# A change to a kernel

A Trainium2 kernel in raw Bass. Each change is traced through the code before it is run; then its result is given, and at the end why.

## The inputs

From the reference program:

~~~python
D_MODEL = 1024
BATCH = 1
SEQ = 256
DEPTH = 2
GRID_W = 64
CTX_LEN = 256
N_MIXERS = 3
ADA_CHUNKS = 6
NORM_EPS = 1e-6
CONV_KERNEL = 31
DA_HEAD_DIM = 64
DA_HEADS = D_MODEL // (2 * DA_HEAD_DIM)
DA_Q_BLOCK = 128
ROPE_THETA = 10000.0
ROPE_FREQS = DA_HEAD_DIM // 4
GDN_DK = 128
GDN_DV = 128
GDN_HEADS = D_MODEL // GDN_DK
GDN_SHORT_CONV = 5
GDN_CHUNK = 64
GDN_QK_W = GDN_HEADS * GDN_DK
GDN_V_W = GDN_HEADS * GDN_DV
GDN_CONV_CH = 2 * GDN_QK_W + GDN_V_W
GDN_IN_W = GDN_CONV_CH + GDN_V_W + 4 * GDN_HEADS
N_EXPERTS = 16
N_GROUPS = 4
GROUP_SIZE = N_EXPERTS // N_GROUPS
TOP_K = 2
D_EXPERT = 512
kernel_name = 'hybrid_conv_diffattn_gdn_moe_dit'
~~~

The reference program's inputs, by name, type and shape:

~~~text
x: float32 [1, 256, 1024]
c: float32 [1, 1024]
ctx: float32 [1, 256, 1024]
c_ctx: float32 [1024]
ada_w: float32 [2, 1024, 6144]
ada_b: float32 [2, 6144]
norm_mix_g: float32 [2, 1024]
norm_ffn_g: float32 [2, 1024]
final_norm_g: float32 [1024]
conv_pw1_w: float32 [1, 1024, 2048]
conv_pw1_b: float32 [1, 2048]
conv_dw_w: float32 [1, 31, 1024]
conv_dw_b: float32 [1, 1024]
conv_ln_g: float32 [1, 1024]
conv_ln_b: float32 [1, 1024]
conv_pw2_w: float32 [1, 1024, 1024]
conv_pw2_b: float32 [1, 1024]
diff_w_qkv: float32 [1, 1024, 3072]
diff_lambda: float32 [1, 4, 64]
diff_subln_g: float32 [1, 128]
diff_w_o: float32 [1, 1024, 1024]
gdn_w_in: float32 [0, 1024, 4128]
gdn_conv_w: float32 [0, 5, 3072]
gdn_a_log: float32 [0, 2, 8]
gdn_dt_bias: float32 [0, 2, 8]
gdn_norm_g: float32 [0, 128]
gdn_w_o: float32 [0, 1024, 1024]
router_w: float32 [1024, 16]
router_b: float32 [16]
moe_w_gate: float32 [2, 16, 1024, 512]
moe_w_up: float32 [2, 16, 1024, 512]
moe_w_down: float32 [2, 16, 512, 1024]
~~~

## The kernel

This version passes the check below. Parts that the changes do not touch are left out, as marked.

~~~python
from contextlib import ExitStack
import math
import numpy as np
import concourse.bass as bass
from concourse import mybir
F32 = mybir.dt.float32
I32 = mybir.dt.int32
U32 = mybir.dt.uint32
ALU = mybir.AluOpType
ACT = mybir.ActivationFunctionType
AX = mybir.AxisListType
P = 128
D = 1024
KC = D // P
SEQ, CTX = 256, 256
NTOK = SEQ + CTX
NT = NTOK // P
DEPTH = 2
# ... lines 19 to 23 left out
HEADS = 8
HD = 64
E = 16
GROUPS = 4
GS = E // GROUPS
FE = 512
FC = FE // P
# ... lines 31 to 40 left out
QW = 32
# ... lines 42 to 47 left out
C_PASS = C_GKEY + NT * GROUPS
C_EXP = C_PASS + OVER * E
# ... lines 50 to 60 stand in the diff
          (("pw1", 0, 0), 2), (("pw1", 0, 2), 3)]
         + [(REST[0], 4), (REST[1], 5), (REST[2], 6), (("pw1", 0, 1), 0), (("pw1", 0, 3), 1)]
         + [(key, (4, 5, 6)[n % 3]) for n, key in enumerate(REST) if n >= 3]
         + [(("pw2", 0, 0), 2), (("pw2", 0, 1), 3)])
SEQ_B = [(("qkv", 0, n), slot) for n, slot in zip((0, 2, 4, 1, 3, 5), (0, 1, 4, 5, 2, 3))] + [(("wo", 0, 0), 0), (("wo", 0, 1), 1)]
SETS = [((0, 1, 4), (5, 2, 3)), ((4, 5, 2), (3, 0, 1))]
FILL = [range(n, n + 2) for n in range(4, 12, 2)] + [range(n, n + 3) for n in range(12, 24, 3)]
UNITS = 2 * HEADS
PLAN = []
# ... lines 70 to 87 stand in the diff
        PLACE[_key] = (_slot, len(_held[_slot]), _held[_slot][-1] if _held[_slot] else None)
        _held[_slot].append(_key)
    for _b in range(2):
        for _k in range(3):
            _slot = SETS[_l][_b][_k]
            PLACE[("moe", _l, _b, _k)] = (_slot, len(_held[_slot]), _held[_slot][-1])
# ... lines 94 to 124 left out
def build(nc, a, out):
    with ExitStack() as ctx:
        def sb(name, shape, dt=F32):
            return ctx.enter_context(nc.sbuf_tensor(name, shape, dt))
# ... lines 129 to 131 left out
        X = sb("X", [P, KC, NTOK])
        H = sb("H", [P, KC, NTOK])
        UB = sb("UB", [P, KC * 2 * UW])
        V = sb("V", [P, KC * NTOK])
# ... lines 136 to 148 left out
        R = sb("R", [P, NTOK])
# ... lines 150 to 163 left out
        t1 = sb("t1", [P, 12, NT])
        wk = sb("wk", [P, 2, NT])
# ... lines 166 to 171 stand in the diff
        ovI = sb("ovI", [P, 3, 8], I32)
        novI = sb("novI", [P, 1], I32)
        zrow = sb("zrow", [P, D])
        ps = ctx.enter_context(nc.psum_tensor("ps", [P, 8, 512], F32))
# ... lines 176 to 180 left out
        hrow = UB[:, 0:2 * D].rearrange("p (b d) -> p b d", b=2)
        hT = UB[:, 2 * D:4 * D].rearrange("p (b d) -> p b d", b=2)
        yrow = V[:, 0:2 * D].rearrange("p (b d) -> p b d", b=2)
        eg = V[:, 2 * D:2 * D + FE]
        ea = V[:, 2 * D + FE:2 * D + 2 * FE]
        eaT = V[:, 3 * D:3 * D + FE]
# ... lines 187 to 194 left out
        Hs = nc.dram_tensor("token_rows", (2 * NTOK + P, D), F32, kind="Internal").ap()
        Ys = nc.dram_tensor("expert_rows", (2 * NTOK + P, D), F32, kind="Internal").ap()
        def C(at, n=P):
            return cst[:, at:at + n]
        ident, mean, head_mean, ones, before, rot = (C(k) for k in (C_ID, C_MEAN, C_HEAD, C_ONE, C_BEFORE, C_ROT))
# ... lines 200 to 223 left out
        n_sq, n_ms, n_hr, n_h = sem("n_sq"), sem("n_ms"), sem("n_hr"), sem("n_h")
        NORM = {k: i for i, k in enumerate(("mix0", "ffn0", "mix1", "ffn1", "fin"))}
        def chunk_done(eng, s, name, k):
            eng.wait_ge(s, NORM[name] * KC + k + 1)
        class Moe:
            def __init__(self, l):
                def s(k):
                    return sem(f"m{l}_{k}")
                self.route_p, self.route_c, self.route_t, self.score_r, self.pair_r, self.rank_p = (
                    s(k) for k in ("route_p", "route_c", "route_t", "score_r", "pair_r", "rank_p"))
                self.slot_r, self.over_r = s("slot_r"), s("over_r")
# ... lines 235 to 243 stand in the diff
                self.y_in = [s("y_in0"), s("y_in1")][0:l and 1 or 2]
                self.w1_r = s("w1_r")
                self.mix_r, self.mix_t, self.mix_x = (s(k) for k in ("mix_r", "mix_t", "mix_x"))
        moes = [Moe(l) for l in range(DEPTH)]
        VECS = 9
        TL = [NT, SEQ // P]
        T0 = [0, CTX // P]
# ... lines 251 to 259 left out
        def landed(eng, key):
            eng.wait_ge(w_in[PLACE[key][0]], 16 * (PLACE[key][1] + 1))
        last_read = {}
# ... lines 263 to 265 left out
        last_read[("pw1", 0, 0)] = last_read[("pw1", 0, 2)] = (pw1_p, KC)
        last_read[("pw1", 0, 1)] = last_read[("pw1", 0, 3)] = (pw1_p, 2 * KC)
        last_read[("pw2", 0, 0)], last_read[("pw2", 0, 1)] = (pw2_p, KC // 2), (pw2_p, KC)
        for n in range(2):
            for q in range(3):
                last_read[("qkv", 0, 2 * q + n)] = (prod_p, 12 * n + 4 * (q + 1))
# ... lines 272 to 283 stand in the diff
            is_k, g = divmod(r % 8, 4)
            h = 4 * (r // 8) + g
            return K[:, h, CTX:NTOK] if is_k else Q[:, h, :]
        def gate_tile(s):
            return ring[:, s, :].rearrange("p (j n) -> p j n", j=KC)
        def down_tile(s):
            return ring[:, s, :].rearrange("p (j n) -> p j n", j=FC)
        block = ctx.enter_context(nc.Block())
        @block.sync
# ... lines 293 to 299 stand in the diff
                    sp.wait_ge(x_t, KC)
                kind, l, m = key
                sp.dma_start(piece(key), piece_src(kind, l, m)).then_inc(w_in[PLACE[key][0]], 16)
# ... lines 303 to 306 left out
            def experts(l):
                m = moes[l]
                for b in range(2):
                    for k, src in enumerate(expert_srcs(l, b)):
                        free(("moe", l, b, k))
                        slot = SETS[l][b][k]
                        sp.dma_start(ring[:, slot, :], src).then_inc(w_in[slot], 16)
                M = TM[l]
                sp.wait_ge(m.slot_r, 1)
                for b in range(2):
                    r = sp.value_load(offI[0:1, b:b + 1], min_val=0, max_val=2 * NTOK)
# ... lines 318 to 338 stand in the diff
                    with sp.Fori(0, n_over) as j:
                        e = sp.value_load(ovI[0:1, 0, bass.ds(j, 1)], min_val=0, max_val=E - 1)
                        step_done(sp, m, j, "free")
                        for k, src in enumerate(expert_srcs(l, e)):
                            sp.dma_start(ring[:, SETS[l][0][k], :], src).then_inc(m.o_w, 16)
                    sp.wait_ge(m.end, 1)
                with sp.Else():
                    sp.nop()
            sp.dma_start(Wt[:, 0:2, :], a["ctx"][0].rearrange("(t p) d -> p t d", p=P)).then_inc(x_in, 16)
            sp.dma_start(Wt[:, 2:4, :], a["x"][0].rearrange("(t p) d -> p t d", p=P)).then_inc(x_in, 16)
            sp.wait_ge(cst_in, 16)
            sp.wait_ge(vecA_in, 64)
# ... lines 351 to 357 stand in the diff
            for t in range(2):
                sp.dma_start(out[0, t * P:(t + 1) * P, :], Wt[:, t, :]).then_inc(out_w, 16)
            sp.wait_ge(out_w, 32)
        @block.gpsimd
        def _(pool):
            pool.memset(UB[:, :], 0.0).then_inc(pad_z, 1)
            pool.wait_ge(ada_t, DEPTH * ADA_PC)
            pool.memset(zrow[:, :], 0.0).then_inc(pad_z, 1)
            pool.wait_ge(pad_z, 2)
            for rows in (Hs, Ys):
# ... lines 368 to 374 stand in the diff
                    for k in range(2):
                        pool.indirect_dma_start(
                            Hs[:, :], bass.IndirectOffsetOnAxis(ap=slot[:, k * NT + t:k * NT + t + 1].bitcast(U32), axis=0),
                            Wt[:, t, :], None).then_inc(m.scat, 16)
                if l == 0:
                    pool.wait_ge(hs_pad, 32)
# ... lines 381 to 414 stand in the diff
                for t in range(T):
                    for k, dst in enumerate((Wt, Ht)):
                        pool.indirect_dma_start(
                            dst[:, t, :], None, Ys[:, :],
                            bass.IndirectOffsetOnAxis(ap=slot[:, k * NT + t:k * NT + t + 1].bitcast(U32), axis=0)
                        ).then_inc(m.y_in[t // 2], 16)
# ... lines 421 to 423 left out
        def _(pe):
            def turn(out, in_, n=P):
                return pe.transpose(out, in_, ident[0:n, 0:n])
            def ada_rows(g):
                key = ("ada", g // ADA_PC, g % ADA_PC)
# ... lines 429 to 445 left out
            def norm(name, sq, c0, bank):
                for k in range(KC):
                    chunk_done(pe, n_sq, name, k)
                    mm = pe.matmul(ps[:, bank, c0:NTOK], mean, sq[:, k, c0:NTOK], start=(k == 0), stop=(k == KC - 1))
# ... lines 450 to 456 stand in the diff
                    chunk_done(pe, n_h, f"ffn{l}", k)
                    q, r = k % QUADS, k // QUADS
                    mm = pe.matmul(ps[q * QW:(q + 1) * QW, 3, c0:NTOK], rw[:, k, :], H[:, k, c0:NTOK],
                                   start=(r == 0), stop=(r == KC // QUADS - 1))
                mm.then_inc(m.route_p, 1)
                for t in range(T):
# ... lines 463 to 481 left out
                def rows_turned(b, s):
                    hv = hrow[:, b, :].rearrange("p (n j) -> p j n", j=KC)
                    for k in range(KC):
                        mm = turn(ps[:, 5 + k // 4, (k % 4) * P:(k % 4 + 1) * P], hv[:, k, :])
# ... lines 486 to 558 stand in the diff
                    with pe.Fori(0, n_over) as j:
                        pe.wait_ge(m.o_in, j * 16 + 16)
# ... lines 561 to 575 stand in the diff
                pe.nop().then_inc(m.end, 1)
                for g in range(KC * T // 2):
                    st, k = g // KC + t0 // 2, g % KC
# ... lines 579 to 610 left out
            for j in range(KC):
                if j >= 2:
                    pe.wait_ge(pw1_g, j - 1)
                for h in (1, 0):
                    key = ("pw1", 0, 2 * h + j // 4)
# ... lines 616 to 637 left out
            for j in range(KC):
                key = ("pw2", 0, j // 4)
# ... lines 640 to 642 left out
                for k in range(KC):
                    if j == 0:
                        pe.wait_ge(ln_s, k + 1)
                    mm = pe.matmul(ps[:, 4 + j % 4, :], piece(key)[:, k, (j % 4) * P:(j % 4 + 1) * P], H[:, k, :],
                                   start=(k == 0), stop=(k == KC - 1))
                mm.then_inc(pw2_p, 1)
# ... lines 649 to 655 stand in the diff
                key = ("qkv", 0, 2 * q + n)
                landed(pe, key)
                bank = (6, 5)[i % 2] if n == 0 else 6
# ... lines 659 to 664 stand in the diff
                    else:
                        c0 = 0 if q else CTX
                        mm = pe.matmul(ps[:, bank, c0:NTOK], piece(key)[:, k, g * P:(g + 1) * P], H[:, k, c0:NTOK],
                                       start=(k == 0), stop=(k == KC - 1))
                mm.then_inc(prod_p, 1)
            def rotate(r):
# ... lines 671 to 675 left out
            def scores(u):
# ... lines 677 to 684 left out
            def weights(u):
# ... lines 686 to 691 left out
            def values(h):
# ... lines 693 to 698 left out
                    mm = pe.matmul(ps[:, 5, 0:SEQ], Wt[:, k, h * P:(h + 1) * P], aT[h % 2][:, k, :],
                                   start=(k == 0), stop=(k == NT - 1))
# ... lines 701 to 707 stand in the diff
            pe.wait_ge(o_n, HEADS // 2)
            for j in range(KC):
                key = ("wo", 0, j // 4)
                landed(pe, key)
# ... lines 712 to 728 left out
        def _(act):
            def rows(dst, src, n):
                act.dma_start(dst, src.rearrange("(r p) -> r p", p=P) if n > 1 else src).then_inc(
                    vecA_in if dst.tensor.name == rowsA.name else vec_in, 16)
# ... lines 733 to 753 left out
            act.activation(sc[:, :, 0], colA[:, A_CC:A_CC + KC], ACT.Silu).then_inc(c_silu, 1)
            act.activation(sc[:, :, 1], colA[:, A_C:A_C + KC], ACT.Silu).then_inc(c_silu, 1)
            def ada_rows_copy(g):
# ... lines 757 to 759 left out
                act.copy(adaR[:, g % 2, :], ps[:, g % 2, :]).then_inc(ada_r, 1)
            def ada_copy(g):
                l, n = divmod(g, ADA_PC)
                act.wait_ge(ada_t, g + 1)
                act.copy(mod[l][:, 4 * n:4 * n + 4, :].rearrange("p a b -> p (a b)"), ps[:, 7, 0:8]).then_inc(ada_c, 1)
            def squares(c0, ready):
                for k in range(KC):
                    act.wait_ge(*ready(k))
                    act.activation(Vt[:, k, c0:NTOK], X[:, k, c0:NTOK], ACT.Square).then_inc(n_sq, 1)
            def take_root(name, bank, c0):
# ... lines 770 to 773 left out
                act.activation(R[:, c0:NTOK], ps[:, bank, c0:NTOK], ACT.Sqrt, bias=epsc[:, 0:1]).then_inc(root, 1)
            def modulate(name, l, which, c0):
                for k in range(KC):
                    chunk_done(act, n_hr, name, k)
                    for st in range(c0 // CTX, 2):
                        v = H[:, k, st * CTX:(st + 1) * CTX]
                        i = act.activation(v, v, ACT.Identity, bias=mod[l][:, (3 * which) * KC + k, st:st + 1],
                                           scale=modA[:, which, k, st:st + 1])
# ... lines 782 to 788 stand in the diff
                    if g == 2:
                        act.wait_ge(m.route_t, 1)
                        act.activation(score[:, 0:T, :].rearrange("p t e -> p (t e)"), ps[:, 2, 0:T * E],
# ... lines 792 to 824 stand in the diff
                    act.wait_ge(m.y_in[t // 2], 64)
                    act.mul(Wt[:, t, :], Wt[:, t, :], wk[:, 0, t:t + 1]).then_inc(m.w1_r, 1)
            for k in range(KC):
                act.wait_ge(x_t, k + 1)
                act.copy(X[:, k, :], ps[:, 4 + k % 4, :]).then_inc(x_c, 1)
# ... lines 830 to 879 left out
            def product_copy(i):
                n, r = divmod(i, 12)
                q, g = divmod(r, 4)
                bank = (6, 5)[i % 2] if n == 0 else 6
# ... lines 884 to 906 left out
            parts = {"product": product_copy, "scores": exponentials, "weights": turned_copy}
# ... lines 908 to 922 left out
            for g in range(4):
                act.wait_ge(fin_t, g + 1)
                act.copy(Wt[:, g // 2, (g % 2) * 512:(g % 2 + 1) * 512], ps[:, 4 + g, :]).then_inc(fin_c, 1)
        @block.vector
        def _(v):
            count = [0]
            def link(i):
                count[0] += 1
                i.then_inc(dve, 1)
                v.wait_ge(dve, count[0])
# ... lines 933 to 937 left out
            def norm(name, c0):
                rstd(name, c0)
                for k in range(KC):
                    v.tensor_tensor(H[:, k, c0:NTOK], X[:, k, c0:NTOK], R[:, c0:NTOK], ALU.mult).then_inc(n_hr, 1)
            def bias_mods(l, a0, a1):
                link(v.tensor_tensor(mod[l][:, a0:a1, :], mod[l][:, a0:a1, :],
                                     colA[:, A_ADA + l * MODC + a0:A_ADA + l * MODC + a1].unsqueeze(2).to_broadcast([P, a1 - a0, 2]), ALU.add))
            def gain(l, which):
                at = (B_FFN if which else B_MIX) + l * KC
                return v.scalar_tensor_tensor(modA[:, which, :, :], mod[l][:, (3 * which + 1) * KC:(3 * which + 2) * KC, :],
# ... lines 948 to 954 stand in the diff
                def per_tok(x):
                    return x.unsqueeze(2).to_broadcast([P, T, E])
                def tok(n):
                    return t1[:, n, 0:T]
                ekey = cst[:, C_EKEY:C_EKEY + T * E].rearrange("p (t e) -> p t e", t=T)
# ... lines 960 to 990 left out
                for k in range(2):
# ... lines 992 to 998 left out
                    if k == 0:
                        link(v.scalar_tensor_tensor(te(msel), one, -3.0 * BIG, te(msel), ALU.mult, ALU.add))
                v.tensor_tensor(pair[:, 1, 0:T, :], te(tA), te(tB), ALU.add)
                v.tensor_tensor(pair[:, 0, 0:T, :], oh[:, 0, 0:T, :], oh[:, 1, 0:T, :], ALU.add).then_inc(m.pair_r, 1)
                v.wait_ge(m.rank_p, 1)
                def sums(q):
# ... lines 1005 to 1010 stand in the diff
                for t in range(1, T):
                    link(v.tensor_tensor(tB[:, t, :], before_t, sums(0)[:, t - 1, :], ALU.add))
                    before_t = tB[:, t, :]
                link(v.tensor_tensor(te(tB), te(tB), sums(2), ALU.add))
                mine = ov[:, :, :].rearrange("p a b -> p (a b)")[:, 0:2 * T * E].rearrange("p (k t e) -> p k t e", k=2, t=T)
# ... lines 1016 to 1023 left out
                v.tensor_copy(offI[:, :], ints[:, 0, :]).then_inc(m.slot_r, 1)
                for k in range(2):
                    link(v.tensor_tensor(te(sel), te(score), oh[:, k, 0:T, :], ALU.mult))
                    link(v.tensor_reduce(tok(4 + k), te(sel), AX.X, ALU.add))
                link(v.tensor_tensor(tok(6), tok(4), tok(5), ALU.add))
# ... lines 1029 to 1035 stand in the diff
                    link(v.scalar_tensor_tensor(tA[:, 0, :], num, float(k * M), tA[:, 0, :], ALU.is_gt, ALU.add))
                link(v.tensor_copy(cum[:, 0, 8:8 + E], tA[:, 0, :]))
# ... lines 1038 to 1064 left out
                v.nop().then_inc(m.over_r, 1)
# ... lines 1066 to 1069 left out
                def rows(b, i):
                    for h in range(2):
                        v.wait_ge(m.h_t, i * 4 + (2 * b + h + 1))
                        c = rows_copy(b, h)
                    c.then_inc(m.h_c, 1)
                def turned(b, i):
# ... lines 1076 to 1120 stand in the diff
                    v.wait_ge(m.y_in[t // 2], 64)
                    v.wait_ge(m.w1_r, t + 1)
                    v.scalar_tensor_tensor(Wt[:, t, :], Ht[:, t, :], wk[:, 1, t:t + 1], Wt[:, t, :],
                                           ALU.mult, ALU.add).then_inc(m.mix_r, 1)
                for g in range(KC * T // 2):
# ... lines 1126 to 1128 left out
                    v.scalar_tensor_tensor(X[:, k, cs], ps[:, 4 + g % 4, 0:CTX], mod[l][:, 5 * KC + k, st:st + 1],
                                           X[:, k, cs], ALU.mult, ALU.add).then_inc(m.mix_x, 1)
# ... lines 1131 to 1145 left out
            for j0 in range(0, KC, 2):
                for j in (j0, j0 + 1):
                    v.wait_ge(pw1_p, 2 * j + 2)
                    v.wait_ge(pw1_s, j + 1)
                    v.scalar_tensor_tensor(U[:, j, :, PAD:PAD + SEQ],
# ... lines 1151 to 1153 left out
                                           ALU.add, ALU.mult).then_inc(pw1_g, 1)
# ... lines 1155 to 1175 left out
            v.tensor_tensor(gb2[:, :, :], mod[0][:, 2 * KC:3 * KC, :],
                            colB[:, B_PW2:B_PW2 + KC].unsqueeze(2).to_broadcast([P, KC, 2]), ALU.mult).then_inc(modA_r, 1)
# ... lines 1178 to 1183 left out
            for k in range(KC):
                v.tensor_tensor(Vt[:, k, :], Vt[:, k, :], R[:, :], ALU.mult).then_inc(lnz, 1)
            for j in range(KC):
                v.wait_ge(pw2_t, j + 1)
                v.tensor_tensor(X[:, j, :], X[:, j, :], sg[:, j % 2, :], ALU.add).then_inc(pw2_x, 1)
# ... lines 1189 to 1194 left out
            v.wait_ge(moes[0].mix_x, 2 * KC)
# ... lines 1196 to 1200 left out
            v.nop().then_inc(lam_s, 1)
            link(v.tensor_scalar(subg[:, :], colB[:, B_SUB:B_SUB + 1], 1.0 - LAM_INIT, None, ALU.mult))
            cos, sin = cst[:, C_COS:C_COS + SEQ], cst[:, C_SIN:C_SIN + SEQ]
            def rotary(r):
                t = rotated(r)
                part = R[:, (r % 2) * SEQ:(r % 2 + 1) * SEQ]
# ... lines 1207 to 1211 left out
                v.tensor_tensor(t, t, part, ALU.add).then_inc(rot_r, 1)
# ... lines 1213 to 1215 left out
            def maxima(u):
                b = u % 2
                for c in range(2):
# ... lines 1219 to 1222 left out
                    v.tensor_scalar(sm[:, b, c, 0:1], sm[:, b, c, 2:3], -SCALE, None, ALU.mult).then_inc(s_m, 1)
            def combine(u):
# ... lines 1225 to 1227 left out
                link(v.tensor_tensor(sm[:, b, 1, 3:4], sm[:, b, 1, 3:4], lamt[:, 5:6], ALU.mult))
                link(v.tensor_scalar(pr[:, b, 0, :], pr[:, b, 0, :], sm[:, b, 0, 3:4], None, ALU.mult))
                v.scalar_tensor_tensor(pr[:, b, 0, :], pr[:, b, 1, :], sm[:, b, 1, 3:4], pr[:, b, 0, :],
                                       ALU.mult, ALU.add).then_inc(s_a, 1)
# ... lines 1232 to 1238 stand in the diff
            for g in range(HEADS // 2):
                v.wait_ge(root, ROOTS["heads"] + g)
# ... lines 1241 to 1245 left out
                v.scalar_tensor_tensor(o, o, subg[:, 0:1], r, ALU.mult, ALU.mult).then_inc(o_n, 1)
            for j in range(KC):
                v.wait_ge(wo_p, j + 1)
                v.scalar_tensor_tensor(X[:, j, CTX:NTOK], ps[:, 4 + j % 4, CTX:NTOK], mod[1][:, 2 * KC + j, 1:2],
                                       X[:, j, CTX:NTOK], ALU.mult, ALU.add).then_inc(wo_x, 1)
# ... lines 1251 to 1253 left out
            v.wait_ge(moes[1].mix_x, KC)
            rstd("fin", CTX)
            for k in range(KC):
                v.scalar_tensor_tensor(H[:, k, CTX:NTOK], X[:, k, CTX:NTOK], colB[:, B_FIN + k:B_FIN + k + 1],
                                       R[:, CTX:NTOK], ALU.mult, ALU.mult).then_inc(n_h, 1)
# ... lines 1259 to 1278 left out
~~~

## The check

Each version is built for the chip and then run in the instruction-level simulator with its race detector on. The run must end, and the outputs must be finite and agree with the reference within bounds. A version can fail by a data race, a semaphore race, a deadlock, NaN or inf, wrong values, a read of memory that it has not written, or a refusal by the build. The simulator fills memory that was never written with NaN and refuses most reads of bytes that still belong to an earlier tile. The race detector takes semaphore waits and drains, with what follows from them, as order. Queue order serves between TensorE's matmuls and transposes, except in the row-tile case below; on another engine it does not order a compute instruction's write after an earlier compute instruction's read, whatever the distance. It also counts as data races, when nothing orders them, two engines on one PSUM bank and 32-partition quadrant, reads included; two matmuls from different row tiles of one tiling mode into one bank and quadrant; and two Pool instructions in which different Q7 cores both read or both write the same 16 partitions, the cores being counted from each operand's start partition. A wait on an engine's compute instruction covers its earlier compute instructions. Most reads of SBUF or PSUM bytes last written under another tensor's name are refused, padding included.

## Change 1, to the kernel above

~~~diff
--- before.py
+++ after.py
@@ -50,11 +50,12 @@
 C_SEL = C_EXP + OVER * E
 C_SELE = C_SEL + 2
 C_END = C_SELE + E
-STEPS = ("free", "turned", "rows", "gate", "silu", "up", "act", "act_turned", "act_rows", "down", "out")
+STEPS = ("free", "turned", "rows", "gate_up", "silu", "act", "act_turned", "act_rows", "down", "out")
 A_ADA, A_C, A_CC, A_PW1 = 0, DEPTH * MODC, DEPTH * MODC + KC, DEPTH * MODC + 2 * KC
 B_MIX, B_FFN, B_FIN, B_DWB, B_LNG, B_LNB, B_PW2, B_SUB = 0, 16, 32, 40, 48, 56, 64, 72
 B_ROWS = 73
 TM = [P, P // 2]
+MH = P // 2
 ADA_PC = ADA * D // FE
 REST = [("ada", 0, n) for n in range(4, ADA_PC)] + [("ada", 1, n) for n in range(ADA_PC)]
 SEQ_A = ([(("ada", 0, 0), 4), (("ada", 0, 1), 5), (("ada", 0, 2), 0), (("ada", 0, 3), 1),
@@ -70,18 +71,20 @@
 for _i in range(12):
     PLAN += [("product", _i)] + ([("rotate", _i - 1)] if 1 <= _i <= 8 else [])
 _next = 12
-for _u in range(UNITS + 1):
+for _u in range(UNITS + 3):
     if _u < UNITS:
         PLAN.append(("scores", _u))
+    if _u >= 4 and _u % 2 == 0:
+        PLAN.append(("values", (_u - 3) // 2))
+    if 2 <= _u < UNITS + 2:
+        PLAN.append(("weights", _u - 2))
     for _ in range((2 - _u % 2) if _u < UNITS // 2 else 0):
         PLAN.append(("product", _next))
         if 13 <= _next <= 20:
             PLAN.append(("rotate", _next - 5))
         _next += 1
-    if _u >= 1:
-        PLAN.append(("weights", _u - 1))
-        if _u % 2 == 0:
-            PLAN.append(("values", _u // 2 - 1))
+    if 1 <= _u <= UNITS:
+        PLAN.append(("combine", _u - 1))
 PLACE, _held = {}, [[] for _ in range(RING + 1)]
 for _l, _seq in enumerate((SEQ_A, SEQ_B)):
     for _key, _slot in _seq:
@@ -166,6 +169,7 @@
         slot = sb("slot", [P, 2 * NT], I32)
         ints = sb("ints", [P, 2, 24])
         offI = sb("offI", [P, 24], I32)
+        numI = sb("numI", [P, E], I32)
         cum = sb("cum", [P, 2, 8 + E])
         ov = sb("ov", [P, 4, OVER * E])
         ovf = sb("ovf", [P, 2, 8])
@@ -235,9 +239,9 @@
                 self.rows_t, self.rows_c, self.scat = s("rows_t"), s("rows_c"), s("scat")
                 self.h_in = [s("h_in0"), s("h_in1")]
                 self.h_t, self.h_c = s("h_t"), s("h_c")
-                self.gate_p, self.gate_s, self.up_p, self.act_r = (s(k) for k in ("gate_p", "gate_s", "up_p", "act_r"))
+                self.gate_p, self.gate_s, self.act_r, self.down_p, self.y_c = (
+                    [s(f"{k}{h}") for h in range(TM[l] // MH)] for k in ("gate_p", "gate_s", "act_r", "down_p", "y_c"))
                 self.act_t, self.act_c = s("act_t"), s("act_c")
-                self.down_p, self.y0_c, self.y1_c = s("down_p"), s("y0_c"), s("y1_c")
                 self.y_out, self.y_free = s("y_out"), s("y_free")
                 self.end = s("end")
                 self.o_step, self.o_in, self.o_w, self.o_out = (s(k) for k in ("o_step", "o_in", "o_w", "o_out"))
@@ -272,12 +276,34 @@
             last_read[("wo", 0, n)] = (wo_p, KC // 2 * (n + 1))
         for l in range(DEPTH):
             for b in range(2):
-                last_read[("moe", l, b, 0)] = (moes[l].gate_p, E - 1 + b)
-                last_read[("moe", l, b, 1)] = (moes[l].up_p, E - 1 + b)
-                last_read[("moe", l, b, 2)] = (moes[l].down_p, 2 * (E - 1 + b))
+                for k, products in enumerate((moes[l].gate_p, moes[l].gate_p, moes[l].down_p)):
+                    last_read[("moe", l, b, k)] = (products, E - 1 + b)
         def expert_landed(eng, l, b, k, i):
             slot, n, _ = PLACE[("moe", l, b, k)]
             eng.wait_ge(w_in[slot], i * 16 + 16 * (n + 1))
+        def gate_out(h):
+            return ps[0:MH, h, :]
+        def up_out(h):
+            return ps[MH:P, h, :]
+        def acts(x, h):
+            return x[h * MH:(h + 1) * MH, :]
+        def down_out(h):
+            return ps[:, 3 + h, :]
+        def y_part(b, h):
+            return yrow[:, b, h * 512:(h + 1) * 512]
+        def write_rows(pool, b, h, r, s):
+            for c in range(2):
+                pool.dma_start(Ys[bass.ds(r + h * MH, MH), c * 512:(c + 1) * 512],
+                               y_part(b, h)[c * MH:(c + 1) * MH, :]).then_inc(s, 16)
+        def with_half(eng, h, e, run, skip):
+            if h == 0:
+                run()
+                return
+            n = eng.value_load(numI[0:1, bass.ds(e, 1)], min_val=0, max_val=2 * NTOK)
+            with eng.If(n > MH):
+                run()
+            with eng.Else():
+                skip()
         def step_done(eng, m, j, step):
             eng.wait_ge(m.o_step, j * len(STEPS) + (STEPS.index(step) + 1))
         def rotated(r):
@@ -293,7 +319,9 @@
         def _(sp):
             def free(key):
                 if PLACE[key][2] is not None:
-                    sp.wait_ge(*last_read[PLACE[key][2]])
+                    sems, n = last_read[PLACE[key][2]]
+                    for s in sems if isinstance(sems, list) else [sems]:
+                        sp.wait_ge(s, n)
             def load(key):
                 free(key)
                 if PLACE[key][0] == RING and PLACE[key][1] == 0:
@@ -318,21 +346,25 @@
                     sp.wait_ge(m.scat, 32 * TL[l])
                     sp.wait_ge(hs_pad, 32)
                     sp.dma_start(hrow[0:M, b, :], Hs[bass.ds(r, M), :]).then_inc(m.h_in[b], 16)
+                r = sp.value_load(offI[0:1, 2:3], min_val=0, max_val=2 * NTOK)
+                sp.wait_ge(m.h_t, 2)
+                sp.dma_start(hrow[0:M, 0, :], Hs[bass.ds(r, M), :]).then_inc(m.h_in[0], 16)
                 with sp.Fori(0, E // 2 - 1) as i:
                     for b in range(2):
                         for k, src in enumerate(expert_srcs(l, i * 2 + (2 + b))):
                             if k == 0:
-                                r = sp.value_load(offI[0:1, bass.ds(i * 2 + (b + 2), 1)], min_val=0, max_val=2 * NTOK)
+                                for s in m.gate_p:
+                                    sp.wait_ge(s, i * 2 + (b + 1))
+                            elif k == 2:
+                                r = sp.value_load(offI[0:1, bass.ds(i * 2 + (b + 3), 1)], min_val=0, max_val=2 * NTOK)
                                 sp.wait_ge(m.scat, 32 * TL[l])
-                                sp.wait_ge(m.h_t, i * 4 + (2 * b + 2))
-                                sp.dma_start(hrow[0:M, b, :], Hs[bass.ds(r, M), :]).then_inc(m.h_in[b], 16)
-                                sp.wait_ge(m.gate_p, i * 2 + (b + 1))
-                            elif k == 1:
-                                sp.wait_ge(m.up_p, i * 2 + (b + 1))
-                            else:
-                                sp.wait_ge(m.down_p, i * 4 + 2 * (b + 1))
+                                sp.wait_ge(m.h_t, i * 4 + (2 * b + 4))
+                                sp.dma_start(hrow[0:M, 1 - b, :], Hs[bass.ds(r, M), :]).then_inc(m.h_in[1 - b], 16)
+                                for s in m.down_p:
+                                    sp.wait_ge(s, i * 2 + (b + 1))
                             slot = SETS[l][b][k]
                             sp.dma_start(ring[:, slot, :], src).then_inc(w_in[slot], 16)
+                sp.wait_ge(m.h_in[0], 16 * (E // 2 + 1))
                 sp.wait_ge(m.over_r, 1)
                 n_over = sp.value_load(novI[0:1, 0:1], min_val=0, max_val=OVER)
                 with sp.If(n_over > 0):
@@ -351,7 +383,10 @@
             for key, _ in SEQ_A:
                 load(key)
             experts(0)
-            for key, _ in SEQ_B:
+            for n, (key, _) in enumerate(SEQ_B):
+                if n == 2:
+                    for s in moes[0].y_in:
+                        sp.wait_ge(s, 64)
                 load(key)
             experts(1)
             sp.wait_ge(fin_c, 2 * KC // 4)
@@ -368,7 +403,7 @@
                 pool.dma_start(rows[2 * NTOK:2 * NTOK + P, :], zrow[:, :]).then_inc(hs_pad, 16)
             def experts(l):
                 m = moes[l]
-                T, M = TL[l], TM[l]
+                T, M, NH = TL[l], TM[l], TM[l] // MH
                 pool.wait_ge(m.slot_r, 1)
                 for t in range(T):
                     pool.wait_ge(m.rows_c, 2 * (t + 1))
@@ -381,34 +416,39 @@
                 for b in range(2):
                     pool.nop().then_inc(m.y_free, 1)
                 def write(b, i):
-                    r = pool.value_load(offI[0:1, bass.ds(i * 2 + b, 1)], min_val=0, max_val=2 * NTOK)
-                    pool.wait_ge(m.y0_c, i * 2 + (b + 2))
-                    pool.wait_ge(m.y1_c, i * 2 + (b + 2))
-                    pool.dma_start(Ys[bass.ds(r, M), :], yrow[0:M, b, :]).then_inc(m.y_out, 16)
-                    pool.wait_ge(m.y_out, i * 32 + 16 * (b + 1))
+                    e = i * 2 + b
+                    r = pool.value_load(offI[0:1, bass.ds(e, 1)], min_val=0, max_val=2 * NTOK)
+                    for h in range(NH):
+                        def rows():
+                            pool.wait_ge(m.y_c[h], e + 2)
+                            write_rows(pool, b, h, r, m.y_out)
+                            pool.wait_ge(m.y_out, e * 32 * NH + 32 * (h + 1))
+                        def none():
+                            for c in range(2):
+                                pool.dma_start(Ys[2 * NTOK + P - 1:2 * NTOK + P, c * QW:(c + 1) * QW],
+                                               zrow[0:1, c * QW:(c + 1) * QW]).then_inc(m.y_out, 16)
+                            pool.wait_ge(m.y_out, e * 32 * NH + 32 * (h + 1))
+                        with_half(pool, h, e, rows, none)
                     pool.nop().then_inc(m.y_free, 1)
                 with pool.Fori(0, E // 2 - 1) as i:
                     for b in range(2):
                         write(b, i)
                 for b in range(2):
-                    r = pool.value_load(offI[0:1, E - 2 + b:E - 1 + b], min_val=0, max_val=2 * NTOK)
-                    pool.wait_ge(m.y0_c, E + b)
-                    pool.wait_ge(m.y1_c, E + b)
-                    pool.dma_start(Ys[bass.ds(r, M), :], yrow[0:M, b, :]).then_inc(m.y_out, 16)
-                    pool.wait_ge(m.y_out, 16 * (E - 1 + b))
-                    pool.nop().then_inc(m.y_free, 1)
+                    write(b, E // 2 - 1)
                 pool.wait_ge(m.over_r, 1)
                 n_over = pool.value_load(novI[0:1, 0:1], min_val=0, max_val=OVER)
                 with pool.If(n_over > 0):
                     with pool.Fori(0, n_over) as j:
                         r = pool.value_load(ovI[0:1, 1, bass.ds(j, 1)], min_val=0, max_val=2 * NTOK)
                         step_done(pool, m, j, "free")
+                        pool.wait_ge(m.h_in[0], 16 * (E // 2 + 1))
                         pool.wait_ge(m.scat, 32 * T)
                         pool.dma_start(hrow[0:M, 0, :], Hs[bass.ds(r, M), :]).then_inc(m.o_in, 16)
                         step_done(pool, m, j, "out")
                         r = pool.value_load(ovI[0:1, 2, bass.ds(j, 1)], min_val=0, max_val=2 * NTOK)
-                        pool.dma_start(Ys[bass.ds(r, M), :], yrow[0:M, 0, :]).then_inc(m.o_out, 16)
-                        pool.wait_ge(m.o_out, j * 16 + 16)
+                        for h in range(NH):
+                            write_rows(pool, 0, h, r, m.o_out)
+                        pool.wait_ge(m.o_out, j * 32 * NH + 32 * NH)
                 with pool.Else():
                     pool.nop()
                 pool.wait_ge(m.end, 1)
@@ -450,7 +490,7 @@
                 mm.then_inc(n_ms, 1)
             def experts(l):
                 m = moes[l]
-                T, t0, M = TL[l], T0[l], TM[l]
+                T, t0, M, NH = TL[l], T0[l], TM[l], TM[l] // MH
                 c0 = t0 * P
                 pe.wait_ge(rw_in, 32)
                 for k in range(KC):
@@ -486,73 +526,81 @@
                         if s is m.h_t and k == 3:
                             mm.then_inc(s, 1)
                     mm.then_inc(s, 1)
-                def product_in(b, bank, w, s):
+                tiles = [[gate_tile(SETS[l][b][0]), gate_tile(SETS[l][b][1]), down_tile(SETS[l][b][2])] for b in range(2)]
+                def product_in(b, h):
                     for k in range(KC):
-                        mm = pe.matmul(ps[0:M, bank, :], hT[:, b, k * P:k * P + M], w[:, k, :],
-                                       start=(k == 0), stop=(k == KC - 1))
-                    mm.then_inc(s, 1)
+                        for dst, w in ((gate_out(h), tiles[b][0]), (up_out(h), tiles[b][1])):
+                            mm = pe.matmul(dst, hT[:, b, k * P + h * MH:k * P + (h + 1) * MH], w[:, k, :],
+                                           start=(k == 0), stop=(k == KC - 1))
+                    return mm
                 def act_turned(s):
                     av = ea.rearrange("p (n j) -> p j n", j=FC)
                     for k in range(FC):
                         mm = turn(ps[:, 2, k * P:(k + 1) * P], av[:, k, :])
                     mm.then_inc(s, 1)
-                def product_down(w, s):
-                    for h in range(2):
-                        for k in range(FC):
-                            mm = pe.matmul(ps[0:M, 3 + h, :], eaT[:, k * P:k * P + M], w[:, k, h * 512:(h + 1) * 512],
-                                           start=(k == 0), stop=(k == FC - 1))
-                        if h or s is m.down_p:
-                            mm.then_inc(s, 1)
-                tiles = [[gate_tile(SETS[l][b][0]), gate_tile(SETS[l][b][1]), down_tile(SETS[l][b][2])] for b in range(2)]
-                def gate(b, i, first=False):
-                    if not first:
-                        pe.wait_ge(m.gate_s, i * 2 + b)
-                    pe.wait_ge(m.h_c, i * 2 + (b + 1))
-                    expert_landed(pe, l, b, 0, i)
-                    product_in(b, 0, tiles[b][0], m.gate_p)
+                def product_down(b, h):
+                    for k in range(FC):
+                        for c in range(2):
+                            mm = pe.matmul(down_out(h)[c * MH:(c + 1) * MH, :], eaT[:, k * P + h * MH:k * P + (h + 1) * MH],
+                                           tiles[b][2][:, k, c * 512:(c + 1) * 512], start=(k == 0), stop=(k == FC - 1))
+                    return mm
                 def rows(b, i):
                     pe.wait_ge(m.h_in[b], i * 16 + 16)
                     rows_turned(b, m.h_t)
+                def gate_up(b, i, first=False):
+                    e = i * 2 + b
+                    pe.wait_ge(m.h_c, e + 1)
+                    expert_landed(pe, l, b, 0, i)
+                    expert_landed(pe, l, b, 1, i)
+                    for h in range(NH):
+                        def run():
+                            if not first:
+                                pe.wait_ge(m.act_r[h], e)
+                            product_in(b, h).then_inc(m.gate_p[h], 1)
+                        def skip():
+                            pe.wait_ge(m.gate_p[0], e + 1)
+                            pe.nop().then_inc(m.gate_p[h], 1)
+                        with_half(pe, h, e, run, skip)
                 def turned(b, i):
-                    pe.wait_ge(m.act_r, i * 2 + (b + 1))
+                    for s in m.act_r:
+                        pe.wait_ge(s, i * 2 + (b + 1))
                     act_turned(m.act_t)
-                def up(b, i):
-                    expert_landed(pe, l, b, 1, i)
-                    product_in(b, 1, tiles[b][1], m.up_p)
                 def down(b, i):
+                    e = i * 2 + b
                     expert_landed(pe, l, b, 2, i)
-                    pe.wait_ge(m.act_c, i * 2 + (b + 1))
-                    pe.wait_ge(m.y0_c, i * 2 + (b + 1))
-                    pe.wait_ge(m.y1_c, i * 2 + (b + 1))
-                    product_down(tiles[b][2], m.down_p)
+                    pe.wait_ge(m.act_c, e + 1)
+                    for h in range(NH):
+                        def run():
+                            pe.wait_ge(m.y_c[h], e + 1)
+                            product_down(b, h).then_inc(m.down_p[h], 1)
+                        def skip():
+                            pe.wait_ge(m.down_p[0], e + 1)
+                            pe.nop().then_inc(m.down_p[h], 1)
+                        with_half(pe, h, e, run, skip)
                 pe.wait_ge(m.over_r, 1)
                 pe.wait_ge(m.rows_c, 2 * T)
                 rows(0, 0)
-                gate(0, 0, first=True)
+                gate_up(0, 0, first=True)
                 rows(1, 0)
-                up(0, 0)
                 with pe.Fori(0, E // 2 - 1) as i:
-                    gate(1, i)
+                    gate_up(1, i)
+                    turned(0, i)
                     rows(0, i + 1)
-                    turned(0, i)
-                    up(1, i)
                     down(0, i)
-                    gate(0, i + 1)
+                    gate_up(0, i + 1)
+                    turned(1, i)
                     rows(1, i + 1)
-                    turned(1, i)
-                    up(0, i + 1)
                     down(1, i)
                 last = E // 2 - 1
-                gate(1, last)
+                gate_up(1, last)
                 turned(0, last)
-                up(1, last)
                 down(0, last)
                 turned(1, last)
                 down(1, last)
                 pe.wait_ge(m.over_r, 1)
                 n_over = pe.value_load(novI[0:1, 0:1], min_val=0, max_val=OVER)
-                pe.wait_ge(m.y0_c, E + 1)
-                pe.wait_ge(m.y1_c, E + 1)
+                for s in m.y_c:
+                    pe.wait_ge(s, E + 1)
                 pe.wait_ge(m.y_free, E + 2)
                 pe.nop().then_inc(m.o_step, 1)
                 with pe.If(n_over > 0):
@@ -561,15 +609,17 @@
                         pe.wait_ge(m.o_w, j * 48 + 48)
                         rows_turned(0, m.o_step)
                         step_done(pe, m, j, "rows")
-                        product_in(0, 0, tiles[0][0], m.o_step)
-                        step_done(pe, m, j, "silu")
-                        product_in(0, 1, tiles[0][1], m.o_step)
+                        for h in range(NH):
+                            mm = product_in(0, h)
+                        mm.then_inc(m.o_step, 1)
                         step_done(pe, m, j, "act")
                         act_turned(m.o_step)
                         step_done(pe, m, j, "act_rows")
-                        product_down(tiles[0][2], m.o_step)
+                        for h in range(NH):
+                            mm = product_down(0, h)
+                        mm.then_inc(m.o_step, 1)
                         step_done(pe, m, j, "out")
-                        pe.wait_ge(m.o_out, j * 16 + 16)
+                        pe.wait_ge(m.o_out, j * 32 * NH + 32 * NH)
                         pe.nop().then_inc(m.o_step, 1)
                 with pe.Else():
                     pe.nop()
@@ -649,7 +699,6 @@
             norm("ffn0", Vt, 0, 2)
             experts(0)
             norm("mix1", Vt, 0, 2)
-            chunk_done(pe, n_h, "mix1", KC - 1)
             def product(i):
                 n, r = divmod(i, 12)
                 q, g = divmod(r, 4)
@@ -659,6 +708,8 @@
                 if i >= 2:
                     pe.wait_ge(prod_c, i - 1 if n == 0 else i)
                 for k in range(KC):
+                    if i == 0:
+                        chunk_done(pe, n_h, "mix1", k)
                     if q == 2:
                         mm = pe.matmul(ps[:, bank, :], H[:, k, g * P:(g + 1) * P], piece(key)[:, k, :],
                                        start=(k == 0), stop=(k == KC - 1))
@@ -701,7 +752,8 @@
                 mm.then_inc(o_p, 1)
             parts = {"product": product, "rotate": rotate, "scores": scores, "weights": weights, "values": values}
             for part, n in PLAN:
-                parts[part](n)
+                if part in parts:
+                    parts[part](n)
             for g in range(HEADS // 2):
                 pe.wait_ge(o_sq, g + 1)
                 pe.matmul(ps[:, g, :], head_mean, V[:, g * 512:(g + 1) * 512], start=True, stop=True).then_inc(o_ms, 1)
@@ -782,7 +834,7 @@
                     i.then_inc(n_h, 1)
             def experts(l):
                 m = moes[l]
-                T, M = TL[l], TM[l]
+                T, NH = TL[l], TM[l] // MH
                 act.wait_ge(m.route_p, 1)
                 act.copy(R[:, T0[l] * P:NTOK], ps[:, 3, T0[l] * P:NTOK]).then_inc(m.route_c, 1)
                 for g in range(2 * T):
@@ -792,33 +844,40 @@
                                        ACT.Sigmoid).then_inc(m.score_r, 1)
                     act.wait_ge(m.rows_t, g + 1)
                     act.copy(Wt[:, g // 2, (g % 2) * 512:(g % 2 + 1) * 512], ps[:, 4 + g % 4, :]).then_inc(m.rows_c, 1)
-                def silu(b, i):
-                    act.wait_ge(m.gate_p, i * 2 + (b + 1))
-                    act.activation(eg[0:M, :], ps[0:M, 0, :], ACT.Silu).then_inc(m.gate_s, 1)
-                def out_half(b, i):
-                    act.wait_ge(m.down_p, i * 4 + (2 * b + 1))
+                def silu(e, first=False):
+                    for h in range(NH):
+                        def run():
+                            act.wait_ge(m.gate_p[h], e + 1)
+                            if not first:
+                                act.wait_ge(m.act_r[h], e)
+                            act.activation(acts(eg, h), gate_out(h), ACT.Silu).then_inc(m.gate_s[h], 1)
+                        def skip():
+                            act.wait_ge(m.gate_s[0], e + 1)
+                            act.nop().then_inc(m.gate_s[h], 1)
+                        with_half(act, h, e, run, skip)
+                def output(b, i):
+                    act.wait_ge(m.down_p[0], i * 2 + (b + 1))
                     act.wait_ge(m.y_free, i * 2 + (b + 1))
-                    act.copy(yrow[0:M, b, 0:512], ps[0:M, 3, :]).then_inc(m.y0_c, 1)
-                act.nop().then_inc(m.y0_c, 1)
-                silu(0, 0)
+                    act.copy(y_part(b, 0), down_out(0)).then_inc(m.y_c[0], 1)
+                act.nop().then_inc(m.y_c[0], 1)
+                silu(0, first=True)
                 with act.Fori(0, E // 2 - 1) as i:
-                    act.wait_ge(m.act_r, i * 2 + 1)
-                    silu(1, i)
-                    out_half(0, i)
-                    act.wait_ge(m.act_r, i * 2 + 2)
-                    silu(0, i + 1)
-                    out_half(1, i)
+                    silu(i * 2 + 1)
+                    output(0, i)
+                    silu(i * 2 + 2)
+                    output(1, i)
                 last = E // 2 - 1
-                act.wait_ge(m.act_r, E - 1)
-                silu(1, last)
-                out_half(0, last)
-                out_half(1, last)
+                silu(E - 1)
+                output(0, last)
+                output(1, last)
                 act.wait_ge(m.over_r, 1)
                 n_over = act.value_load(novI[0:1, 0:1], min_val=0, max_val=OVER)
                 with act.If(n_over > 0):
                     with act.Fori(0, n_over) as j:
-                        step_done(act, m, j, "gate")
-                        act.activation(eg[0:M, :], ps[0:M, 0, :], ACT.Silu).then_inc(m.o_step, 1)
+                        step_done(act, m, j, "gate_up")
+                        for h in range(NH):
+                            i = act.activation(acts(eg, h), gate_out(h), ACT.Silu)
+                        i.then_inc(m.o_step, 1)
                 with act.Else():
                     act.nop()
                 for t in range(T):
@@ -948,7 +1007,7 @@
                                               1.0, colB[:, at:at + KC].unsqueeze(2).to_broadcast([P, KC, 2]), ALU.add, ALU.mult)
             def experts(l):
                 m = moes[l]
-                T, t0, M = TL[l], T0[l], TM[l]
+                T, t0, M, NH = TL[l], T0[l], TM[l], TM[l] // MH
                 G4 = T * GROUPS
                 def te(x):
                     return x[:, 0:T, :]
@@ -1005,6 +1064,8 @@
                     return ps[:, 2, q * T * E:(q + 1) * T * E].rearrange("p (t e) -> p t e", t=T)
                 off, num = ints[:, 0, 0:E], ints[:, 1, 0:E]
                 v.memset(ints[:, 0, E:24], float(2 * T * P))
+                link(v.tensor_reduce(num, sums(0).rearrange("p t e -> p e t"), AX.X, ALU.add))
+                v.tensor_copy(numI[:, :], num)
                 link(v.tensor_reduce(off, sums(1).rearrange("p t e -> p e t"), AX.X, ALU.add))
                 v.tensor_copy(tB[:, 0, :], off)
                 before_t = off
@@ -1029,7 +1090,6 @@
                 link(v.reciprocal(tok(7), tok(6)))
                 for k in range(2):
                     link(v.tensor_tensor(wk[:, k, 0:T], tok(4 + k), tok(7), ALU.mult))
-                link(v.tensor_reduce(num, sums(0).rearrange("p t e -> p e t"), AX.X, ALU.add))
                 link(v.memset(cum[:, :, :], 0.0))
                 link(v.tensor_scalar(tA[:, 0, :], num, float(M), None, ALU.is_gt))
                 for k in range(2, T * P // M):
@@ -1076,45 +1136,59 @@
                     v.wait_ge(m.act_t, i * 2 + (b + 1))
                     v.tensor_copy(cols(eaT, FC), cols(ps[:, 2, :], FC)).then_inc(m.act_c, 1)
                 def gated(b, i):
-                    v.wait_ge(m.gate_s, i * 2 + (b + 1))
-                    v.wait_ge(m.up_p, i * 2 + (b + 1))
-                    v.tensor_tensor(ea[0:M, :], eg[0:M, :], ps[0:M, 1, :], ALU.mult).then_inc(m.act_r, 1)
-                def out_half(b, i):
-                    v.wait_ge(m.down_p, i * 4 + (2 * b + 2))
-                    v.wait_ge(m.y_free, i * 2 + (b + 1))
-                    v.tensor_copy(yrow[0:M, b, 512:1024], ps[0:M, 4, :]).then_inc(m.y1_c, 1)
-                v.nop().then_inc(m.y1_c, 1)
+                    e = i * 2 + b
+                    for h in range(NH):
+                        def run():
+                            v.wait_ge(m.gate_s[h], e + 1)
+                            v.tensor_tensor(acts(ea, h), acts(eg, h), up_out(h), ALU.mult).then_inc(m.act_r[h], 1)
+                        def skip():
+                            v.wait_ge(m.act_r[0], e + 1)
+                            v.nop().then_inc(m.act_r[h], 1)
+                        with_half(v, h, e, run, skip)
+                def output(b, i):
+                    e = i * 2 + b
+                    for h in range(1, NH):
+                        def run():
+                            v.wait_ge(m.down_p[h], e + 1)
+                            v.wait_ge(m.y_free, e + 1)
+                            v.tensor_copy(y_part(b, h), down_out(h)).then_inc(m.y_c[h], 1)
+                        def skip():
+                            v.wait_ge(m.y_c[h], e + 1)
+                            v.nop().then_inc(m.y_c[h], 1)
+                        with_half(v, h, e, run, skip)
+                for h in range(1, NH):
+                    v.nop().then_inc(m.y_c[h], 1)
                 rows(0, 0)
                 rows(1, 0)
                 gated(0, 0)
                 with v.Fori(0, E // 2 - 1) as i:
-                    rows(0, i + 1)
-                    turned(0, i)
-                    gated(1, i)
-                    out_half(0, i)
-                    rows(1, i + 1)
-                    turned(1, i)
-                    gated(0, i + 1)
-                    out_half(1, i)
+                    for b in range(2):
+                        turned(b, i)
+                        gated(1 - b, i + b)
+                        rows(b, i + 1)
+                        output(b, i)
                 last = E // 2 - 1
                 turned(0, last)
                 gated(1, last)
-                out_half(0, last)
+                output(0, last)
                 turned(1, last)
-                out_half(1, last)
+                output(1, last)
                 n_over = v.value_load(novI[0:1, 0:1], min_val=0, max_val=OVER)
                 with v.If(n_over > 0):
                     with v.Fori(0, n_over) as j:
                         step_done(v, m, j, "turned")
                         rows_copy(0, 0)
                         rows_copy(0, 1).then_inc(m.o_step, 1)
-                        step_done(v, m, j, "up")
-                        v.tensor_tensor(ea[0:M, :], eg[0:M, :], ps[0:M, 1, :], ALU.mult).then_inc(m.o_step, 1)
+                        step_done(v, m, j, "silu")
+                        for h in range(NH):
+                            i = v.tensor_tensor(acts(ea, h), acts(eg, h), up_out(h), ALU.mult)
+                        i.then_inc(m.o_step, 1)
                         step_done(v, m, j, "act_turned")
                         v.tensor_copy(cols(eaT, FC), cols(ps[:, 2, :], FC)).then_inc(m.o_step, 1)
                         step_done(v, m, j, "down")
-                        v.tensor_copy(yrow[0:M, 0, 0:512], ps[0:M, 3, :])
-                        v.tensor_copy(yrow[0:M, 0, 512:1024], ps[0:M, 4, :]).then_inc(m.o_step, 1)
+                        for h in range(NH):
+                            i = v.tensor_copy(y_part(0, h), down_out(h))
+                        i.then_inc(m.o_step, 1)
                 with v.Else():
                     v.nop()
                 for t in range(T):
@@ -1232,7 +1306,7 @@
             def out_copy(h):
                 v.wait_ge(o_p, h + 1)
                 v.tensor_copy(O[:, h, :], ps[:, 5, 0:SEQ]).then_inc(o_c, 1)
-            parts = {"rotate": rotary, "scores": maxima, "weights": combine, "values": out_copy}
+            parts = {"rotate": rotary, "scores": maxima, "combine": combine, "values": out_copy}
             for part, n in PLAN:
                 if part in parts:
                     parts[part](n)
~~~

### Trace

1. Diff by hunk.
- Constants: `STEPS` has ten names, and `MH`=64 is new. `PLAN` moves "weights" to step u+2 and "values" to even steps from 4, and adds "combine".
- `numI` [P,16] I32 is new. `gate_p`, `gate_s`, `act_r`, `down_p` and `y_c` become lists with one entry per 64-token half.
- Helpers: gate in `ps[0:64,h]`, up in `ps[64:128,h]`, down in bank 3+h, plus `write_rows` and `with_half`.
- SP: list waits, hrow prefetch one expert earlier, a `y_in` wait inside SEQ_B.
- Pool: half writes or a dummy DMA to the last pad row.
- PE, ACT, DVE: half products, skip branches, a new order.
- Route: `num` is computed earlier. Product 0 waits on `n_h` chunk by chunk.

2. Layout. For token half h, `product_in` interleaves two accumulation groups in bank h: gate on partitions 0-63, up on 64-127. Does one group's start clear the other's bits? The Trainium skill's PSUM page makes the zero region bank × written quadrants, so quadrants 0-1 and 2-3 are independent. Both use all 128 rows, so there is one row tile. `product_down` puts column half c at partitions 64c of bank 3+h. `write_rows` sends `y_part(b, h)[c * MH:(c + 1) * MH, :]` to rows r+64h, columns 512c. That matches.

3. Operand legality. DVE reads `acts(eg, h)` (SBUF) and `up_out(h)` (PSUM). Only one input is SBUF, so the different start partitions at h=0 do not form the two-SBUF-input case of the VectorE page. ACT moves PSUM 0-63 to SBUF 64-127 at h=1; both starts are on quadrants. DMA partitions come from dim 0.

4. Bank reuse. PE writes banks h for e after `pe.wait_ge(m.act_r[h], e)`, that is after gated(e-1), which itself follows `gate_s[h]`. ACT overwrites eg only after `act_r[h]`≥e. Bank 3+h is rewritten after `y_c[h]`≥e+1, one initial nop plus e copies. In the main expert loop ACT alone reads bank 3 and DVE alone bank 4. Closed.

5. Skip increments. Can a nop overtake an earlier increment of the same semaphore? PE waits `m.gate_p[0], e + 1` or `m.down_p[0], e + 1`, ACT `m.gate_s[0], e + 1`, DVE `m.act_r[0], e + 1` or its own `y_c[h]`≥e+1. Each wait covers the engine's earlier work on that list entry. Every list entry has one incrementing engine. Closed.

6. `numI`: who orders its write before the reads? PE waits `over_r` first. Pool waits `slot_r`, incremented by a later DVE copy. ACT's first load follows `gate_p[0]`≥1, which PE raises after `over_r`. DVE's own load comes after `h_t`, from PE after `over_r`. For layer 1 the rewrite follows `y_in` and `w1_r`, after all layer-0 reads. `num` is linked before the copy.

7. SP prefetch. hrow[0] receives e=0 and e=2 up front. At i, b=0 loads e=2i+3 after `h_t`≥4i+4, so e=2i+1 is turned; b=1 loads 2i+4 after 4i+6, so 2i+2 is turned. First trip: e=3 waits 4, met by rows(1,0). Middle, i=3: e=9 waits 16, the turns of experts 0-7. Last, i=6: e=15 waits 28, then e=16 waits 30, the turns of experts 0-14. `offI[16]` is 2*T*P: 1024 in layer 0, in the zeroed pad; 512 in layer 1, rows scattered in layer 0. hrow[0] totals 9 loads = 144 = 16*(E/2+1), which SP and the overflow path wait for. Later qkv loads follow that SP wait, so attention products are ordered behind the surplus DMA.

8. Deadlock. SP after gate_p 1 loads experts' gate and up for e=2, then hrow e=3, then waits `down_p`≥1. PE runs gate_up(1), turned(0), rows(2) from the preloaded hrow, down(0). Then gate_up(2) finds its two tiles, turned(1), rows(3) finds its hrow, down(1). DVE in order: turned(0), gated(1), rows(2), output(0); each producer precedes in PE order. ACT: silu(1), output(0), silu(2), output(1). The last experts repeat this without rows. `last_read` becomes E-1+b = 15, 16, the exact totals.

9. Shared buffers. ea is rewritten by gated(e+1) after turned(e), which waited `act_t`. eaT is rewritten after act_turned(e+1), issued behind down(e). Banks 5-6 for rows(2) follow gate_up(1)'s `h_c`≥2.

10. Stale halves. If expert 0 has at most 64 tokens, `act_turned` reads ea[64:128] unwritten by gated. The bytes lie in V; Vt squares are written over all tokens by the ffn0 norm, and Vt's definition is left out. If Vt is a view of V they are finite and under the same name. `product_down` reads only eaT columns of halves that run, so stale data reach no result.

11. Pool. Run and skip each raise `y_out` by 32 and wait e*32*NH+32(h+1): e=0 gives 32, 64; e=7 gives 480, 512; e=15 gives 992, 1024. Layer 1 has NH=1 and ends at 512. `y_free` is 2+16=18=E+2. The dummy DMAs hit disjoint 32-column spans of a pad row that no token slot names, and are awaited. Skipped rows lie beyond that expert's count, so their owner writes them.

12. Overflow. Increments per j: PE free, turned; DVE rows; PE gate_up; ACT silu; DVE act; PE act_turned; DVE act_rows; PE down; DVE out. That is ten, in `STEPS` order. `o_out` gains 32*NH per step, as waited. `y_c`≥17 matches 1+16.

13. The SEQ_B wait: `y_in` entries each reach 2 tiles × 2 × 16 = 64, and the gather needs only `end`, not later loads. Product 0 waits all eight `n_h` chunks in turn, each before reading its H chunk. The first one already implies all squares and the finished R, so bank 6's older readers are done.

14. PLAN. weights 0..15 fall at steps 2..17, values 0..7 at 4,6..18, combine 0..15 at 1..16. values(0) follows weights(0) and (1). combine(u-1) stays after maxima(u). A cycle? PE weights(u-2) needs combine(u-2), from step u-1; ACT turned_copy(u-2) follows it. None shows.

15. Does exponentials(u) overwrite pr[u%2] before weights(u-2) reads it? Previously PE issued weights(u-2) before scores(u), so a wait on scores could cover the read. Now it is issued after scores(u). An explicit wait on weights would still serve, and would not block because PE reaches weights(u-2) without exponentials(u). The exponentials lines 884 to 906 are left out, so this point stays open. The bank waits of scores, weights and values are likewise left out.

16. Weighing. Every printed count, bank and ordering closes, including both branches of each half. The riskiest access is the exponentials' write of pr against the delayed weights read, whose wait is not printed; the riskiest printed one is PE's rewrite of bank h, closed by `pe.wait_ge(m.act_r[h], e)`. The forecast is a pass, with a data race in the attention pipeline as the main alternative.

Verdict before the run: it passes the check (chance of passing: 69 in 100).

### Result

The version passed the check.

## Why change 1 passed

A near version failed with a semaphore race:

~~~text
SemaphoreRace: DVE (I-5404) increments semaphore 192:m0_y_c1 from 2 to 3 and is not ordered after Pool (I-6372)'s wait for it >= 2, which can be met by DVE (I-5346) (incremented it to 2) and also by this update: on hardware the wait may pass after either.
~~~

From that version to this one:

~~~diff
--- before.py
+++ after.py
@@ -425,6 +425,8 @@
                             pool.wait_ge(m.y_out, e * 32 * NH + 32 * (h + 1))
                         def none():
-                            pool.wait_ge(m.y_out, e * 32 * NH + 32 * h)
-                            pool.nop().then_inc(m.y_out, 32)
+                            for c in range(2):
+                                pool.dma_start(Ys[2 * NTOK + P - 1:2 * NTOK + P, c * QW:(c + 1) * QW],
+                                               zrow[0:1, c * QW:(c + 1) * QW]).then_inc(m.y_out, 16)
+                            pool.wait_ge(m.y_out, e * 32 * NH + 32 * (h + 1))
                         with_half(pool, h, e, rows, none)
                     pool.nop().then_inc(m.y_free, 1)
@@ -1152,5 +1154,5 @@
                             v.tensor_copy(y_part(b, h), down_out(h)).then_inc(m.y_c[h], 1)
                         def skip():
-                            v.wait_ge(m.act_r[h], e + 1)
+                            v.wait_ge(m.y_c[h], e + 1)
                             v.nop().then_inc(m.y_c[h], 1)
                         with_half(v, h, e, run, skip)
~~~

The easiest place to break is the DVE branch for a skipped second half. Its `v.nop().then_inc(m.y_c[h], 1)` shares a semaphore with the earlier `tensor_copy`. The Trainium skill's PSUM page says a nop is a sequencer instruction that waits only for earlier work to be dispatched, so it can increment before that copy completes.

In the near version the branch waited `v.wait_ge(m.act_r[h], e + 1)`. For e=1 that is `act_r[1]`≥2, raised by gated(1), which DVE issues before output(0). It therefore does not cover output(0), which raises `y_c[1]` to 2.

The message says that the increment from 2 to 3 (I-5404) could itself meet Pool's wait for 2 (I-6372). That wait is likely `pool.wait_ge(m.y_c[h], e + 2)` at e=0. I-5346 is likely output(0)'s increment and I-5404 expert 1's nop.

Now `v.wait_ge(m.y_c[h], e + 1)` asks for the initial nop plus e outputs, the full count before this increment. At e=1 it is 2, so I-5346's update has landed and Pool's wait can be met only by that one. The rule, that a wait must not be meetable by two unordered increments, comes from the message.

The Pool edit, two awaited DMAs instead of a nop adding 32 to `y_out`, came along with it. The message does not show whether it was needed.

The trace in hindsight. The forecast was right. Step 5 decided it: it asked whether a nop can overtake an earlier increment and closed the DVE case with "its own `y_c[h]`≥e+1". Step 11 closed the matching `y_out` counts (32 and 64, 480 and 512, 992 and 1024).



Step 15 left open the reuse of `pr` before the delayed weights read, and steps 10, 14 and 15 rested partly on left-out lines (the definition of Vt, the exponentials, the bank waits). The pass settles those for the simulator's check only; the chip is not run.

To carry over. When a conditional branch replaces an engine instruction by a nop that raises the same semaphore, check that the nop is ordered after the previous increment of that semaphore, or after every wait which that increment can meet; a wait for another semaphore raised earlier in the engine's order does not order it after that increment.
